# A change to a kernel

A Trainium2 kernel in raw Bass. Each change is traced through the code before it is run; then its result is given, and at the end why.

## The inputs

From the reference program:

~~~python
D_MODEL = 2048
BATCH = 1
SEQ = 256
DEPTH = 1
CHUNK = 64
N_META = 16
LEFT_PAD = CHUNK - N_META
Q_BLOCK = 128
MLA_HEADS = 16
Q_LORA = 512
KV_LORA = 512
QK_NOPE = 128
QK_ROPE = 64
V_HEAD = 128
MLA_WIDTH = MLA_HEADS * V_HEAD
MLA_SCALE = (QK_NOPE + QK_ROPE) ** -0.5
RET_HEADS = 8
RET_DK = 256
RET_DV = 256
RET_WIDTH = RET_HEADS * RET_DV
ROPE_BASE = 10000.0
IN_SIZES = (Q_LORA, KV_LORA, QK_ROPE, RET_HEADS * RET_DK, RET_HEADS * RET_DK, RET_WIDTH, RET_WIDTH, D_MODEL, D_MODEL)
IN_WIDTH = sum(IN_SIZES)
N_GROUPS = 4
EXPERTS_PER_GROUP = 8
N_EXPERTS = N_GROUPS * EXPERTS_PER_GROUP
TOP_K = 2
D_FF_EXPERT = 512
MOE_BLOCK = 128
ALPHA = (2.0 * DEPTH) ** 0.25
BETA = (8.0 * DEPTH) ** -0.25
LN_EPS = 1e-5
kernel_name = 'hybrid_mla_retention_hmoe_deepnorm'
_drawn_inputs = setup_inputs
def setup_inputs(seed: int = 0) -> dict:
    key = jax.random.key(seed)
    ks = jax.random.split(key, 24)
    f32 = jnp.float32
    def nrm(k, shape, scale):
        return jax.random.normal(k, shape, f32) * scale
    return {
        'x': nrm(ks[0], (BATCH, SEQ, D_MODEL), 1.0),
        'meta': nrm(ks[1], (N_META, D_MODEL), 1.0),
        'ln_in_g': 1.0 + nrm(ks[2], (D_MODEL,), 0.02),
        'ln_in_b': nrm(ks[3], (D_MODEL,), 0.02),
        'w_in': nrm(ks[4], (DEPTH, D_MODEL, IN_WIDTH), D_MODEL ** -0.5),
        'w_uq': nrm(ks[5], (DEPTH, Q_LORA, MLA_HEADS * (QK_NOPE + QK_ROPE)), Q_LORA ** -0.5),
        'w_ukv': nrm(ks[6], (DEPTH, KV_LORA, MLA_HEADS * (QK_NOPE + V_HEAD)), KV_LORA ** -0.5),
        'cq_g': 1.0 + nrm(ks[7], (DEPTH, Q_LORA), 0.02),
        'ckv_g': 1.0 + nrm(ks[8], (DEPTH, KV_LORA), 0.02),
        'ret_gn_g': 1.0 + nrm(ks[9], (DEPTH, RET_WIDTH), 0.02),
        'w_pa': nrm(ks[10], (DEPTH, MLA_WIDTH, D_MODEL), BETA * MLA_WIDTH ** -0.5),
        'w_pb': nrm(ks[11], (DEPTH, RET_WIDTH, D_MODEL), BETA * RET_WIDTH ** -0.5),
        'w_out': nrm(ks[12], (DEPTH, D_MODEL, D_MODEL), BETA * D_MODEL ** -0.5),
        'ln1_g': 1.0 + nrm(ks[13], (DEPTH, D_MODEL), 0.02),
        'ln1_b': nrm(ks[14], (DEPTH, D_MODEL), 0.02),
        'w_group': nrm(ks[15], (DEPTH, D_MODEL, N_GROUPS), D_MODEL ** -0.5),
        'b_group': nrm(ks[16], (DEPTH, N_GROUPS), 0.01),
        'w_expert': nrm(ks[17], (DEPTH, D_MODEL, N_EXPERTS), D_MODEL ** -0.5),
        'b_expert': nrm(ks[18], (DEPTH, N_EXPERTS), 0.01),
        'w1': nrm(ks[19], (DEPTH, N_EXPERTS, D_MODEL, D_FF_EXPERT), D_MODEL ** -0.5),
        'w3': nrm(ks[20], (DEPTH, N_EXPERTS, D_MODEL, D_FF_EXPERT), D_MODEL ** -0.5),
        'w2': nrm(ks[21], (DEPTH, N_EXPERTS, D_FF_EXPERT, D_MODEL), BETA * D_FF_EXPERT ** -0.5),
        'ln2_g': 1.0 + nrm(ks[22], (DEPTH, D_MODEL), 0.02),
        'ln2_b': nrm(ks[23], (DEPTH, D_MODEL), 0.02),
    }
def setup_inputs(seed=0):
    import zlib
    import numpy as np
    out = dict(_drawn_inputs(seed))
    spreads = {}
    factors = {'w_uq': 2.671,
     'cq_g': 8.0,
     'ckv_g': 8.0,
     'ret_gn_g': 32.166,
     'b_expert': 16.603,
     'ln2_g': 22.495,
     'ln2_b': 22.981,
     'b_group': 40.806}
    for name, (base, spread) in spreads.items():
        noise = np.random.default_rng([zlib.crc32(name.encode()), seed]).standard_normal(out[name].shape)
        drawn = base * np.exp(spread * noise) if base else spread * noise
        out[name] = __import__('jax').numpy.asarray(drawn.astype(out[name].dtype))
    for name, factor in factors.items():
        out[name] = (out[name] * factor).astype(out[name].dtype)
    return out
~~~

## The kernel

This version passes the check below. Parts that the changes do not touch are left out, as marked.

~~~python
from contextlib import ExitStack
import concourse.bass as bass
from concourse import mybir
F32 = mybir.dt.float32
F32R = mybir.dt.float32r
I32 = mybir.dt.int32
U32 = mybir.dt.uint32
ALU = mybir.AluOpType
ACT = mybir.ActivationFunctionType
AXX = mybir.AxisListType.X
P = 128
D_MODEL = 2048
KD = D_MODEL // P
N_META = 16
SEQ = 256
TT = SEQ // P
# ... lines 17 to 25 left out
H_RET, DK = 8, 256
# ... lines 27 to 32 left out
N_GROUPS, PER_GROUP = 4, 8
N_EXP = N_GROUPS * PER_GROUP
FF = 512
KF = FF // P
SLOTS = 64
# ... lines 38 to 41 left out
HELD = 4
# ... lines 43 to 50 left out
N_GB = N_RET + 16 * RET_PAIRS
N_OUT = N_GB + 32
N_UNITS = N_OUT + 16
def need(eng, sem, value):
    if not isinstance(value, int) or value > 0:
        eng.wait_ge(sem, value)
class Chain:
    def __init__(self, eng, sem):
        self.eng, self.sem, self.count, self.shift = eng, sem, 0, 0
    def after(self, ins):
        ins.then_inc(self.sem, 1)
        self.count += 1
        self.eng.wait_ge(self.sem, self.count + self.shift)
# ... lines 64 to 68 left out
def moe_trunk(nc, ins, out):
# ... lines 70 to 72 left out
    def place(name, shape, at, dtype=F32):
        size = 4
        for s in shape[1:]:
            size *= s
        assert base + at + size <= end, (name, base + at + size, end)
        return nc.alloc_sbuf_tensor_at(name, shape, dtype, offset=base + at)
    def sem(name):
        return ctx.enter_context(nc.semaphore(name))
    with ctx:
# ... lines 82 to 90 left out
        mrg = place("mrg", [P, TT, D_MODEL], 165888)
# ... lines 92 to 131 left out
        K0 = 204800
        ident = place("ident", [P, P], K0)
        rot = place("rot", [P, P], K0 + 512)
        ones = place("ones", [P, P], K0 + 1024)
# ... lines 136 to 147 left out
        bst = place("bst", [P, 3, 4, 6], K0 + 6560)
        mv = place("mv", [P, 3, 2], K0 + 6848)
        var = place("var", [P, 4], K0 + 6880)
        rstd = place("rstd", [P, 4], K0 + 6912)
# ... lines 152 to 155 left out
        gap = place("gap", [P, 1], K0 + 7072 + 512)
        alf = place("alf", [P, P], K0 + 7072)
        ps = ctx.enter_context(nc.psum_tensor("ps", [P, 8, 512], F32))
# ... lines 159 to 164 left out
        s_wused = sem("s_wused")
# ... lines 166 to 230 left out
        SCRATCH_ROWS = 2 * SEQ
        OUTSIDE = 4 * SCRATCH_ROWS
        raw2 = place("raw2", [P, RING2, U], 0)
        wl2 = place("wl2", [P, RING2, U], 0, F32R)
        wh2 = place("wh2", [P, HELD, U], 65536, F32R)
# ... lines 236 to 248 stand in the diff
        M0 = 183296
        ab = place("ab", [P, 2, FF], M0)
        sg = place("sg", [P, 4 * SLOTS], M0 + 4096)
        hv = place("hv", [P, KF, SLOTS], M0 + 5120)
        pg = place("pg", [P, TT, 2 * SLOTS], M0 + 6144, F32R)
        pd = place("pd", [P, TT, 2, 2 * SLOTS], M0 + 7168)
        wdc = place("wdc", [P, TT, 2, 2], M0 + 9216)
        wd = place("wd", [P, TT, N_EXP, 2], M0 + 9248)
        rk_ = place("rk_", [P, TT, N_EXP + 2], M0 + 9760)
        wt = place("wt", [P, TT, N_EXP], M0 + 10048)
        asg = place("asg", [P, TT, N_EXP], M0 + 10304)
        lg = place("lg", [P, TT, N_GROUPS + N_EXP], M0 + 10560)
        r1 = place("r1", [P, TT, N_EXP], M0 + 10848)
        r2 = place("r2", [P, TT, N_EXP], M0 + 11104)
        oh1 = place("oh1", [P, TT, N_EXP], M0 + 11360)
        rs = place("rs", [P, 24], M0 + 11616)
        oh2 = place("oh2", [P, TT, N_EXP], K0 + 4736)
# ... lines 266 to 271 stand in the diff
        order = place("order", [P, N_EXP], K0 + 3840)
        brt = place("brt", [P, N_GROUPS + N_EXP], K0 + 7616)
        nxf = place("nxf", [1, 4], K0 + 5664)
        nxi = place("nxi", [1, 4], K0 + 5696, I32)
        tokm = place("tokm", [P, TT], K0 + 5152)
        beyond = place("beyond", [P, 1], K0 + 5184)
        dest = place("dest", [P, 2], K0 + 5216, U32)
        wsc = place("wsc", [P, 2], K0 + 5248)
        yscr = nc.dram_tensor("yscr", (SCRATCH_ROWS, D_MODEL), F32).ap()
# ... lines 281 to 290 stand in the diff
        s_asg = sem("s_asg")
        s_rank = sem("s_rank")
        s_mxr = sem("s_mxr")
        s_mxt = sem("s_mxt")
        s_nx = sem("s_nx")
# ... lines 296 to 311 left out
        s_xg = sem("s_xg")
# ... lines 313 to 332 left out
            return [*range(4), *range(4, 20)] if first else [*range(-4, 20)]
# ... lines 334 to 346 stand in the diff
                    done(sp, turn, x - RING2)
                sp.dma_start(unit_view(raw2, slot2(x)) if len(src.shape) == 3 else raw2[:, slot2(x), :],
                             src).then_inc(s_raw2[slot2(x)], 16)
# ... lines 350 to 356 left out
            def pair(turn, p, first=False):
                up(turn, 0 if first else -4, w1, 2 * p)
                if not first:
                    down(turn, 0, 2 * p - 1)
                up(turn, 4, w3, 2 * p)
                up(turn, 8, w1, 2 * p + 1)
                down(turn, 12, 2 * p)
                up(turn, 16, w3, 2 * p + 1)
            def one_round(turn):
                pair(turn, 0, first=True)
                with sp.Fori(1, PAIRS) as p:
                    pair(turn + p, p)
                down(turn + PAIRS - 1, 20, N_EXP - 1)
# ... lines 370 to 383 left out
            for t in range(TT):
                sp.wait_ge(s_fin, t + 1)
                sp.dma_start(rows_out[:, t, :], acc[:, t, :]).then_inc(s_res, 16)
            sp.wait_ge(s_res, 16 * TT)
        def stage_constants(pool):
            pool.wait_ge(s_m, 9)
            for dst, src in ((ln1g[:, :], ins["ln1_g"].broadcast_to([P, D_MODEL])),
# ... lines 391 to 394 left out
                             (brt[:, N_GROUPS:], ins["b_expert"].broadcast_to([P, N_EXP])),
# ... lines 396 to 406 stand in the diff
                                        oob_is_err=False).then_inc(s_scat[par], 16)
# ... lines 408 to 412 left out
            pool.wait_ge(s_nx, 1)
            more = pool.value_load(nxi[0:1, 0:1], min_val=0, max_val=ROUNDS - 1)
            with pool.If(more > 0):
                pairs(PAIRS + 1, PAIRS * (more + 1) + 1)
# ... lines 417 to 427 stand in the diff
                act.wait_ge(s_raw2[slot2(x)], landed2(turn, x))
                if isinstance(turn, int) and 24 * turn + x < HELD:
                    act.wait_ge(s_wused, N_UNITS)
                else:
                    done(act, turn, x - HELD)
                nc.scalar.activation(wh2[:, x % HELD, :], raw2[:, slot2(x), :], ACT.Copy).then_inc(s_wh2, 1)
            def gathered(g, par, q):
                act.wait_ge(s_gt, 8 * g + q + 1)
                nc.scalar.activation(xg[:, par, 2 * q:2 * q + 2, :, :],
                                     ps[:, 7 - q % 2, :].rearrange("p (k a c) -> p k a c", k=2, a=2),
                                     ACT.Copy).then_inc(s_xg, 1)
            def copy_up(turn, x, j, v):
                done(act, turn, x)
                need(act, s_hm, j)
                nc.scalar.activation(ab[:, v, :], ps[:, v, :], ACT.Copy).then_inc((s_ac, s_bc)[v], 1)
            def sigmoid(j):
                act.wait_ge(s_hm, j + 1)
                nc.scalar.activation(sg[:, :], ps[:, 6, 0:4 * SLOTS], ACT.Sigmoid).then_inc(s_sg, 1)
            def outputs(turn, x, j, par, before_):
                done(act, turn, x)
# ... lines 448 to 456 stand in the diff
                        copy_up(turn, x, 2 * turn + 1, 1)
                    hi(turn, x + HELD)
                    if k == 0 and not first:
                        sigmoid(2 * turn - 1)
                    if k == 3:
                        copy_up(turn, x, 2 * turn, 0)
                    if k == 7 and not first:
                        outputs(turn, x, 2 * turn - 1, 1, turn - 1)
                    if k == 12:
                        sigmoid(2 * turn)
                    if k == 15:
                        copy_up(turn, x, 2 * turn + 1, 0)
                    if k == 19:
                        outputs(turn, x, 2 * turn, 0, turn)
# ... lines 471 to 480 stand in the diff
                    pair(turn + 2 * i + 1, 1)
# ... lines 482 to 496 stand in the diff
                with act.Fori(0, more) as r:
# ... lines 498 to 537 stand in the diff
                own.after(nc.vector.tensor_reduce(top, values, AXX, ALU.max))
# ... lines 539 to 541 left out
                own.after(nc.vector.tensor_reduce(top, tmp, AXX, ALU.min))
# ... lines 543 to 569 stand in the diff
            own.after(nc.vector.tensor_tensor(rk_[:, :, 0:E], pr, r1[:, :, :], ALU.add))
# ... lines 571 to 576 left out
                                        ALU.is_equal).then_inc(s_pg, 1)
# ... lines 578 to 611 stand in the diff
                ranks = rk_[:, :, bass.ds(2 * p, 2)].unsqueeze(3).broadcast_to([P, TT, 2, 2 * SLOTS])
                nc.vector.tensor_tensor(pd[:, :, :, :], slots, ranks, ALU.is_equal)
                nc.vector.tensor_copy(wdc[:, :, :, :], wd[:, :, bass.ds(2 * p, 2), :]).then_inc(s_pd, 1)
            def hidden(j, par, before_):
# ... lines 616 to 626 left out
                nc.vector.tensor_scalar_mul(hx[:, :, 0:SLOTS], hv[:, :, :], 1.0).then_inc(s_hxh, 1)
                dve.wait_ge(s_hxh, j + 1)
                nc.vector.tensor_tensor(hx[:, :, SLOTS:2 * SLOTS], hv[:, :, :], hx[:, :, 0:SLOTS].bitcast(F32),
                                        ALU.subtract).then_inc(s_hxl, 1)
            def output_rest(j, par):
                dve.wait_ge(s_yc, j + 1)
# ... lines 633 to 644 stand in the diff
                        gather_matrix(turn + 1, 2 * p + 2)
                    if k == 7 and not first:
                        output_rest(2 * turn - 1, 1)
                    if k == 9:
                        select(turn, p)
                    if k == 12:
# ... lines 651 to 666 stand in the diff
                with dve.Fori(0, more) as r:
                    nc.vector.tensor_scalar_add(rk_[:, :, :], rk_[:, :, :], -float(SLOTS)).then_inc(s_next, 1)
# ... lines 669 to 675 left out
            for t in range(TT):
# ... lines 677 to 688 left out
                nc.vector.tensor_scalar_add(var[:, t:t + 1], mv[:, t, 1:2], EPS).then_inc(s_var, 1)
            dve.wait_ge(s_ln2, 32)
            for t in range(TT):
                dve.wait_ge(s_rstd, 2 * RET_PAIRS + 5 + t)
                fin.after(nc.vector.tensor_scalar(acc[:, t, :], acc[:, t, :], mv[:, t, 0:1], rstd[:, t:t + 1],
# ... lines 694 to 720 stand in the diff
                    need(pe, s, v)
                need(pe, s_xg, 8 * g + max(q - 1, 0))
                bank = ps[:, 7 - q % 2, :].rearrange("p (k a h s) -> p k a h s", k=2, a=2, h=2)
                for b in range(2):
                    for h, src in enumerate((xh1, xl1)):
                        for t in range(TT):
                            m = nc.tensor.matmul(bank[:, b, :, h, :], src[:, t, 2 * q + b, :],
                                                 pg[:, t, :].rearrange("p (a s) -> p a s", a=2),
                                                 start=t == 0, stop=t == 1, skip_group_check=True)
                m.then_inc(s_gt, 1)
            def unit(turn, x, pairs_, start, stop):
# ... lines 732 to 737 left out
                for i, (o, s, c) in enumerate(pairs_):
                    st, sp_ = (start and (i == 0 or not one)), (stop and (i == 3 or not one))
                    if raw:
                        m = nc.tensor.matmul(o, s.bitcast(F32), raw2[:, slot2(x), c:c + 512], start=st, stop=sp_,
                                             skip_group_check=True)
                    else:
                        nc.tensor.matmul(o, s, wh2[:, x % HELD, c:c + 512], start=st, stop=False, skip_group_check=True)
                        m = nc.tensor.matmul(o, s, wl2[:, slot2(x), c:c + 512], start=False, stop=sp_,
                                             skip_group_check=True)
# ... lines 747 to 752 left out
            def mix(turn, j, a, *waits):
# ... lines 754 to 763 left out
                for t in range(TT):
# ... lines 765 to 777 stand in the diff
                    if k == 8:
# ... lines 779 to 799 left out
                    if k == 12:
                        mix(turn, j, 0, (s_xg, 8 * (turn + 1) + 4))
# ... lines 802 to 809 stand in the diff
                    pair(turn + 2 * i + 1, 1)
                last = turn + PAIRS - 1
                j = 2 * last + 1
                mix(last, j, 1, (s_xg, 8 * (last + 2)))
                pe.wait_ge(s_hxl, j + 1)
                pe.wait_ge(s_ye[0], last + 1)
# ... lines 816 to 825 stand in the diff
                    one_round(PAIRS * (r + 1))
# ... lines 827 to 877 left out
        def _(act):
            def hi(n, turn=0):
                landed = 16 * (n // RING1 + 1 + turn + more_loads(n))
                act.wait_ge(s_raw[n % RING1], landed)
                need(act, s_wused, n - RING1 + 1 + 4 * turn if n >= RING1 else 0)
                c = 4 * unit_width(n)
                nc.scalar.activation(wh[:, n % RING1, 0:c], raw1[:, n % RING1, 0:c], ACT.Copy).then_inc(s_wh, 1)
# ... lines 885 to 992 left out
            def gates(turn, first=False):
                for k in range(8):
# ... lines 995 to 998 left out
                    if k == 4:
                        act.wait_ge(s_wused, N_GB + 4 + 8 * turn)
# ... lines 1001 to 1007 left out
                gates(i)
# ... lines 1009 to 1017 stand in the diff
            def lo(n, turn=0):
                dve.wait_ge(s_wh, n + 1 + 4 * turn)
                c = 4 * unit_width(n)
                nc.vector.tensor_tensor(wl[:, n % RING1, 0:c], raw1[:, n % RING1, 0:c],
                                        wh[:, n % RING1, 0:c].bitcast(F32), ALU.subtract).then_inc(s_wl, 1)
# ... lines 1023 to 1259 left out
            for b in range(KD):
                dve.wait_ge(s_mth, b + 1)
                nc.vector.tensor_tensor(otl[:, b, :], ps[:, b % 8, 0:SEQ], oth[:, b, :].bitcast(F32),
# ... lines 1263 to 1276 stand in the diff
        def _(pool):
            for dst, src in CONSTS:
                pool.dma_start(dst, src).then_inc(s_const, 16)
            pool.wait_ge(s_half, 1)
            def inverse_roots(count, c0, c1):
                pool.wait_ge(s_var, count)
                nc.gpsimd.tensor_tensor(rstd[:, c0:c1], var[:, c0:c1], half[:, c0:c1], ALU.pow).then_inc(s_rstd, 1)
# ... lines 1284 to 1295 left out
        def _(pe):
# ... lines 1297 to 1582 left out
            for b in range(KD):
                need(pe, s_mtl, b - 7)
                for t in range(TT):
                    m = nc.tensor.transpose(ps[:, b % 8, P * t:P * (t + 1)], mrg[:, t, P * b:P * (b + 1)],
                                            ident[:, :])
# ... lines 1588 to 1595 stand in the diff
                            c = X0 + P * t
                            for q in range(4):
                                for x, (s, w) in enumerate(((hth, alh), (hth, all_), (htl, alh))):
                                    nc.tensor.matmul(ps[:, bank + t, P * q:P * (q + 1)], s[:, 4 * j + q, c:c + P],
                                                     w[:, :], start=q == 0 and x == 0, stop=False,
                                                     skip_group_check=True)
                    n = N_OUT + 4 * j + u
                    pe.wait_ge(s_wl, n + 1)
                    for k in range(4):
                        for t in range(TT):
                            for s, w in ((oth, wh), (oth, wl), (otl, wh)):
                                m = nc.tensor.matmul(ps[:, bank + t, :], s[:, 4 * u + k, P * t:P * (t + 1)],
# ... lines 1608 to 1614 stand in the diff
    f = np.float32
# ... lines 1616 to 1637 left out
    lg = np.log(1.0 - 2.0 ** (-5.0 - np.arange(H_RET)))[None, :, None]
# ... lines 1639 to 1671 left out
~~~

## The check

Each version is built for the chip and then run in the instruction-level simulator with its race detector on. The run must end, and the outputs must be finite and agree with the reference within bounds. A version can fail by a data race, a semaphore race, a deadlock, NaN or inf, wrong values, a read of memory that it has not written, or a refusal by the build. The simulator fills memory that was never written with NaN and refuses most reads of bytes that still belong to an earlier tile.

## Change 1, to the kernel above

~~~diff
--- before.py
+++ after.py
@@ -236,13 +236,21 @@
         xh1 = place("xh1", [P, TT, KD, P], 98304, F32R)
         xl1 = place("xl1", [P, TT, KD, P], 114688, F32R)
         xg = place("xg", [P, 2, KD, 2, 2 * SLOTS], 131072, F32R)
-        h1t = place("h1t", [P, KD, SEQ], 147456)
+        yt = place("yt", [P, KD, SEQ], 49152)
+        bwr = place("bwr", [P, KD, N_GROUPS + N_EXP], 49152)
         acc = place("acc", [P, TT, D_MODEL], 147456)
         hx = place("hx", [P, KF, 2 * SLOTS], 163840, F32R)
         yall = place("yall", [P, 2, D_MODEL], 165888)
         ln1g = place("ln1g", [P, D_MODEL], 183296)
         ln1b = place("ln1b", [P, D_MODEL], 191488)
         wr = place("wr", [P, KD, N_GROUPS + N_EXP], 199680)
+        g1t = place("g1t", [P, KD], 201984)
+        b1t = place("b1t", [P, KD], 202048)
+        gwr = place("gwr", [P, KD, N_GROUPS + N_EXP], 202112)
+        wsum = place("wsum", [P, 2, N_GROUPS + N_EXP], 204416)
+        wsumb = place("wsumb", [P, 2, N_GROUPS + N_EXP], K0 + 3968)
+        lraw = place("lraw", [P, TT, N_GROUPS + N_EXP], K0 + 4256)
+        negmu = place("negmu", [P, TT], K0 + 4576)
         yrow = place("yrow", [P, TT, 2, D_MODEL], 0)
         ln2g = place("ln2g", [P, D_MODEL], 65536)
         ln2b = place("ln2b", [P, D_MODEL], 73728)
@@ -266,6 +274,7 @@
         ohg = place("ohg", [P, TT, N_GROUPS], K0 + 4992)
         eg = place("eg", [P, TT, N_GROUPS], K0 + 5056)
         ex = place("ex", [P, TT, 2], K0 + 5120)
+        gmask = place("gmask", [P, TT, N_GROUPS], K0 + 4608)
         slots2 = place("slots2", [P, 2 * SLOTS], K0 + 2560)
         before = place("before", [P, P], K0 + 3072)
         fold = place("fold", [P, SLOTS], K0 + 3584)
@@ -281,10 +290,14 @@
         s_c2 = sem("s_c2")
         s_tok = sem("s_tok")
         s_h1 = sem("s_h1")
+        s_ws = sem("s_ws")
+        s_wsp = sem("s_wsp")
+        s_wsc = sem("s_wsc")
+        s_co = sem("s_co")
+        s_yt = sem("s_yt")
+        s_ytc = sem("s_ytc")
         s_xh1 = sem("s_xh1")
         s_xl1 = sem("s_xl1")
-        s_h1t = sem("s_h1t")
-        s_h1tc = sem("s_h1tc")
         s_lg = sem("s_lg")
         s_r1 = sem("s_r1")
         s_r2 = sem("s_r2")
@@ -334,13 +347,15 @@
         def step(x, first):
             return x if first and x < 4 else x + 4
         G_AT = (4, 6, 8, 10, 16, 18, 20, 22)
-        G_FIRST = (1, 3, 8, 10, 16, 18, 20, 22)
+        G_FIRST = (8, 9, 10, 11, 16, 18, 20, 22)
         def sync_experts(sp):
             def load(turn, x, src):
                 n = 24 * turn + x if isinstance(turn, int) else None
                 if n is not None and n < RING2:
-                    if n < 4:
+                    if n < 2:
                         sp.wait_ge(s_ob, 2 * RET_PAIRS + 1)
+                    elif n < 4:
+                        sp.wait_ge(s_lg, 1)
                     else:
                         sp.wait_ge(s_wused, N_UNITS)
                 else:
@@ -396,11 +411,14 @@
                              (slots2[:, :], ins["slots"]), (before[:, :], ins["before"]),
                              (fold[:, :], ins["fold"]), (order[:, :], ins["order"])):
                 pool.dma_start(dst, src).then_inc(s_c2, 16)
+            for dst, src in ((g1t, ins["ln1_g"]), (b1t, ins["ln1_b"])):
+                pool.dma_start(dst[:, :], src.rearrange("a (k p) -> p (a k)", p=P),
+                               allow_slow_non_contiguous=True).then_inc(s_c2, 16)
             nc.gpsimd.iota(tokm[:, :], [[P, TT]], -OUTSIDE, 1,
                            allow_small_or_imprecise_dtypes=True).then_inc(s_tok, 1)
         def pool_experts(pool):
             def scatter(filled, par):
-                pool.wait_ge(s_h1, 1)
+                pool.wait_ge(s_h1, TT)
                 pool.wait_ge(s_ye[par], filled)
                 pool.indirect_dma_start(yscr[:, :], bass.IndirectOffsetOnAxis(dest[0:SLOTS, par:par + 1], 0),
                                         yall[0:SLOTS, par, :], None, bounds_check=SCRATCH_ROWS - 1,
@@ -417,11 +435,7 @@
             for par in range(2):
                 pool.wait_ge(s_scat[par], 16 * PAIRS * (more + 1))
             nc.gpsimd.tensor_tensor(marks[:, 5:6], half[:, 0:1], half[:, 0:1], ALU.mult).then_inc(s_all, 1)
-        def scalar_experts(act):
-            act.wait_ge(s_wused, N_UNITS)
-            for b in range(KD):
-                act.wait_ge(s_h1t, b + 1)
-                nc.scalar.activation(h1t[:, b, :], ps[:, b % 8, 0:SEQ], ACT.Copy).then_inc(s_h1tc, 1)
+        def scalar_experts(act, turned):
             def hi(turn, x):
                 if x % 24 in XR:
                     return
@@ -448,9 +462,11 @@
                 need(act, s_scat[par], 16 * before_)
                 nc.scalar.activation(yall[0:SLOTS, par, :].rearrange("p (b c) -> p b c", b=4), ps[0:SLOTS, 2:6, :],
                                      ACT.Copy, scale=wsc[0:SLOTS, par:par + 1]).then_inc(s_yc, 1)
-            def pair(turn, par, first=False):
+            def pair(turn, par, first=False, early=None):
                 for x in body(first):
                     k = step(x, first)
+                    if k == 2 and early:
+                        early()
                     if k == 11:
                         copy_up(turn, x, 2 * turn, 1)
                     if k == 23:
@@ -471,10 +487,11 @@
                     for q in range(8):
                         if k == (G_FIRST if first else G_AT)[q]:
                             gathered(turn + 1, 1 - par, q)
-            def one_round(turn, ready=0):
-                for x in range(ready, HELD):
-                    hi(turn, x)
-                pair(turn, 0, first=True)
+            def one_round(turn, early=None):
+                if not early:
+                    for x in range(HELD):
+                        hi(turn, x)
+                pair(turn, 0, first=True, early=early)
                 pair(turn + 1, 1)
                 with act.Fori(1, PAIRS // 2) as i:
                     pair(turn + 2 * i, 0)
@@ -482,15 +499,24 @@
                 last = turn + PAIRS - 1
                 sigmoid(2 * last + 1)
                 outputs(last, 23, 2 * last + 1, 1, last)
-            for x in range(HELD):
-                hi(0, x)
-            for n in range(2):
-                act.wait_ge(s_r1, n + 1)
-                dst = eg if n == 0 else ex
-                nc.scalar.activation(dst[:, :, :], dst[:, :, :], ACT.Exp).then_inc(s_r2, 1)
-            for q in range(8):
-                gathered(0, 0, q)
-            one_round(0, ready=HELD)
+            def weights_exp():
+                for n in range(2):
+                    act.wait_ge(s_r1, n + 1)
+                    dst = eg if n == 0 else ex
+                    nc.scalar.activation(dst[:, :, :], dst[:, :, :], ACT.Exp).then_inc(s_r2, 1)
+            turned(3)
+            hi(0, 0)
+            hi(0, 1)
+            for t in range(TT):
+                act.wait_ge(s_h1, t + 1)
+                nc.scalar.activation(xh1[:, t, :, :], mrg[:, t, :].rearrange("q (p k) -> q k p", k=KD),
+                                     ACT.Copy).then_inc(s_xh1, 1)
+            for u in range(4):
+                gathered(0, 0, 2 * u)
+                gathered(0, 0, 2 * u + 1)
+                if u < 2:
+                    hi(0, 2 + u)
+            one_round(0, early=weights_exp)
             act.wait_ge(s_nx, 1)
             more = act.value_load(nxi[0:1, 0:1], min_val=0, max_val=ROUNDS - 1)
             with act.If(more > 0):
@@ -498,40 +524,29 @@
                     one_round(PAIRS * (r + 1))
         def vector_experts(dve, own):
             for t in range(TT):
-                if t == 0:
-                    own.after(nc.vector.memset(gap[:, :], 0.0))
                 s = nc.vector.bn_aggr(mv[:, t, :], bst[:, t, :, :].rearrange("p a b -> p (a b)"))
             own.after(s)
             nc.vector.tensor_scalar_add(var[:, 0:2], mv[:, 0:2, 1], EPS).then_inc(s_var, 1)
+            own.after(nc.vector.tensor_scalar_mul(negmu[:, :], mv[:, 0:2, 0], -1.0))
+            dve.wait_ge(s_yt, 4)
+            for t in range(TT):
+                s = nc.vector.scalar_tensor_tensor(mrg[:, t, :], mrg[:, t, :], negmu[:, t:t + 1], ln1g[:, :],
+                                                   ALU.add, ALU.mult)
+            own.after(s)
             dve.wait_ge(s_rstd, 2 * RET_PAIRS + 4)
-            for t in range(TT):
-                s = nc.vector.tensor_scalar(mrg[:, t, :], mrg[:, t, :], mv[:, t, 0:1], rstd[:, t:t + 1],
-                                            ALU.subtract, ALU.mult)
-            own.after(s)
-            dve.wait_ge(s_c2, 160)
-            for t in range(TT):
-                s = nc.vector.tensor_tensor(mrg[:, t, :], mrg[:, t, :], ln1g[:, :], ALU.mult)
-            own.after(s)
-            for t in range(TT):
-                s = nc.vector.tensor_tensor(mrg[:, t, :], mrg[:, t, :], ln1b[:, :], ALU.add)
-            s.then_inc(s_h1, 1)
-            dve.wait_ge(s_h1, 1)
-            dve.wait_ge(s_wused, N_UNITS)
-            h1 = mrg[:, :, :].rearrange("q t (p k) -> q t k p", k=KD)
-            for t in range(TT):
-                nc.vector.tensor_scalar_mul(xh1[:, t, :, :], h1[:, t, :, :], 1.0).then_inc(s_xh1, 1)
-            for t in range(TT):
+            def stream(t):
+                nc.vector.scalar_tensor_tensor(mrg[:, t, :], mrg[:, t, :], rstd[:, t:t + 1], ln1b[:, :], ALU.mult,
+                                               ALU.add).then_inc(s_h1, 1)
+            def stream_rest(t):
                 dve.wait_ge(s_xh1, t + 1)
-                nc.vector.tensor_tensor(xl1[:, t, :, :], h1[:, t, :, :], xh1[:, t, :, :].bitcast(F32),
-                                        ALU.subtract).then_inc(s_xl1, 1)
+                nc.vector.tensor_tensor(xl1[:, t, :, :], mrg[:, t, :].rearrange("q (p k) -> q k p", k=KD),
+                                        xh1[:, t, :, :].bitcast(F32), ALU.subtract).then_inc(s_xl1, 1)
             def lo(turn, x):
                 if x % 24 in XR:
                     return
                 dve.wait_ge(s_wh2, split_units(turn, x) + 1)
                 nc.vector.tensor_tensor(wl2[:, slot2(x), :], raw2[:, slot2(x), :], wh2[:, x % HELD, :].bitcast(F32),
                                         ALU.subtract).then_inc(s_wl2, 1)
-            for x in range(2):
-                lo(0, x)
             def b3(v, n):
                 return v.unsqueeze(2).broadcast_to([P, TT, n])
             def first_max(values, n, oh, tmp, top):
@@ -543,27 +558,27 @@
                 own.after(nc.vector.tensor_tensor(oh, tmp, b3(top, n), ALU.is_equal))
             G, E = N_GROUPS, N_EXP
             dve.wait_ge(s_lg, 1)
-            own.after(nc.vector.tensor_copy(lg[:, :, :], ps[:, 6:8, 0:G + E]))
+            for t in range(TT):
+                s = nc.vector.scalar_tensor_tensor(lraw[:, t, :], wsumb[:, 0, :], negmu[:, t:t + 1],
+                                                   ps[:, t, 0:G + E], ALU.mult, ALU.add)
+            own.after(s)
+            for t in range(TT):
+                s = nc.vector.scalar_tensor_tensor(lg[:, t, :], lraw[:, t, :], rstd[:, t:t + 1], wsumb[:, 1, :],
+                                                   ALU.mult, ALU.add)
+            own.after(s)
             gl, el = lg[:, :, 0:G], lg[:, :, G:G + E]
             own.after(nc.vector.tensor_tensor(r1[:, :, 0:G], gl, brt[:, 0:G].unsqueeze(1).broadcast_to([P, TT, G]), ALU.add))
             first_max(r1[:, :, 0:G], G, ohg[:, :, :], r2[:, :, 0:G], rs[:, 0:2])
-            own.after(nc.vector.tensor_reduce(rs[:, 2:4], gl, AXX, ALU.max))
-            nc.vector.tensor_tensor(eg[:, :, :], gl, b3(rs[:, 2:4], G), ALU.subtract).then_inc(s_r1, 1)
-            dve.wait_ge(s_r2, 1)
-            own.after(nc.vector.tensor_reduce(rs[:, 4:6], eg[:, :, :], AXX, ALU.add))
-            own.after(nc.vector.tensor_tensor(r2[:, :, 0:G], eg[:, :, :], ohg[:, :, :], ALU.mult))
-            own.after(nc.vector.tensor_reduce(rs[:, 6:8], r2[:, :, 0:G], AXX, ALU.add))
-            own.after(nc.vector.reciprocal(rs[:, 4:6], rs[:, 4:6]))
-            own.after(nc.vector.tensor_tensor(rs[:, 6:8], rs[:, 6:8], rs[:, 4:6], ALU.mult))
-            own.after(nc.vector.tensor_scalar(eg[:, :, :], ohg[:, :, :], -1.0, 1e30, ALU.add, ALU.mult))
+            own.after(nc.vector.tensor_scalar(gmask[:, :, :], ohg[:, :, :], -1.0, 1e30, ALU.add, ALU.mult))
             own.after(nc.vector.tensor_tensor(r1[:, :, :], el, brt[:, G:G + E].unsqueeze(1).broadcast_to([P, TT, E]), ALU.add))
             r14 = r1[:, :, :].rearrange("p t (g e) -> p t g e", g=G)
-            own.after(nc.vector.tensor_tensor(r14, r14, eg[:, :, :].unsqueeze(3).broadcast_to([P, TT, G, PER_GROUP]), ALU.add))
+            own.after(nc.vector.tensor_tensor(r14, r14, gmask[:, :, :].unsqueeze(3).broadcast_to([P, TT, G, PER_GROUP]), ALU.add))
             first_max(r1[:, :, :], E, oh1[:, :, :], r2[:, :, :], rs[:, 8:10])
             own.after(nc.vector.scalar_tensor_tensor(r1[:, :, :], oh1[:, :, :], -4e30, r1[:, :, :], ALU.mult, ALU.add))
             first_max(r1[:, :, :], E, oh2[:, :, :], r2[:, :, :], rs[:, 8:10])
             nc.vector.tensor_tensor(asg[:, :, :], oh1[:, :, :], oh2[:, :, :], ALU.add).then_inc(s_asg, 1)
             dve.wait_ge(s_asg, 1)
+            stream(0)
             own.after(nc.vector.tensor_scalar(r1[:, :, :], asg[:, :, :], -1000.0, 1000.0, ALU.mult, ALU.add))
             dve.wait_ge(s_rank, 1)
             pr = ps[:, 6:8, 0:E]
@@ -578,34 +593,45 @@
             gather_matrix(0, 0)
             own.after(nc.vector.scalar_tensor_tensor(r2[:, :, :], pr, 1.0, asg[:, :, :], ALU.add, ALU.mult))
             nc.vector.tensor_reduce(rs[:, 18:19], r2[:, :, :].rearrange("p t e -> p (t e)"), AXX, ALU.max).then_inc(s_mxr, 1)
-            dve.wait_ge(s_mxr, 1)
-            for k, oh in enumerate((oh1, oh2)):
-                own.after(nc.vector.tensor_tensor(r2[:, :, :], oh[:, :, :], el, ALU.mult))
-                own.after(nc.vector.tensor_reduce(rs[:, 10 + 2 * k:12 + 2 * k], r2[:, :, :], AXX, ALU.add))
-            own.after(nc.vector.tensor_tensor(rs[:, 14:16], rs[:, 10:12], rs[:, 12:14], ALU.max))
-            nc.vector.tensor_tensor(ex[:, :, 0], rs[:, 10:12], rs[:, 14:16], ALU.subtract)
-            nc.vector.tensor_tensor(ex[:, :, 1], rs[:, 12:14], rs[:, 14:16], ALU.subtract).then_inc(s_r1, 1)
-            dve.wait_ge(s_mxt, 1)
-            own.after(nc.vector.tensor_reduce(nxf[:, 0:1], ps[0:1, 5, 0:P], AXX, ALU.max))
-            own.after(nc.vector.tensor_scalar(nxf[:, 1:2], nxf[:, 0:1], float(SLOTS), None, ALU.is_gt))
-            own.after(nc.vector.scalar_tensor_tensor(nxf[:, 2:3], nxf[:, 0:1], float(2 * SLOTS), nxf[:, 1:2], ALU.is_gt, ALU.add))
-            own.after(nc.vector.scalar_tensor_tensor(nxf[:, 3:4], nxf[:, 0:1], float(3 * SLOTS), nxf[:, 2:3], ALU.is_gt, ALU.add))
-            nc.vector.tensor_copy(nxi[:, 0:1], nxf[:, 3:4]).then_inc(s_nx, 1)
-            for x in range(2, HELD):
+            stream(1)
+            for t in range(TT):
+                stream_rest(t)
+            for x in range(HELD):
                 lo(0, x)
-            dve.wait_ge(s_r2, 2)
-            own.after(nc.vector.tensor_tensor(rs[:, 16:18], ex[:, :, 0], ex[:, :, 1], ALU.add))
-            own.after(nc.vector.reciprocal(rs[:, 16:18], rs[:, 16:18]))
-            own.after(nc.vector.tensor_tensor(rs[:, 16:18], rs[:, 16:18], rs[:, 6:8], ALU.mult))
-            own.after(nc.vector.tensor_tensor(ex[:, :, :], ex[:, :, :], b3(rs[:, 16:18], 2), ALU.mult))
-            own.after(nc.vector.tensor_tensor(wt[:, :, :], oh1[:, :, :], ex[:, :, 0:1].broadcast_to([P, TT, E]), ALU.mult))
-            own.after(nc.vector.tensor_tensor(r2[:, :, :], oh2[:, :, :], ex[:, :, 1:2].broadcast_to([P, TT, E]), ALU.mult))
-            own.after(nc.vector.tensor_tensor(wd[:, :, :, 0], wt[:, :, :], r2[:, :, :], ALU.add))
-            dve.wait_ge(s_tok, 1)
-            own.after(nc.vector.scalar_tensor_tensor(wd[:, :, :, 1], oh2[:, :, :], float(SEQ),
-                                                     tokm[:, :].unsqueeze(2).broadcast_to([P, TT, E]),
-                                                     ALU.mult, ALU.add))
-            own.after(nc.vector.memset(beyond[:, :], float(OUTSIDE)))
+            def combine_weights():
+                own.after(nc.vector.tensor_reduce(rs[:, 2:4], gl, AXX, ALU.max))
+                nc.vector.tensor_tensor(eg[:, :, :], gl, b3(rs[:, 2:4], G), ALU.subtract).then_inc(s_r1, 1)
+                dve.wait_ge(s_mxr, 1)
+                for k, oh in enumerate((oh1, oh2)):
+                    own.after(nc.vector.tensor_tensor(r2[:, :, :], oh[:, :, :], el, ALU.mult))
+                    own.after(nc.vector.tensor_reduce(rs[:, 10 + 2 * k:12 + 2 * k], r2[:, :, :], AXX, ALU.add))
+                own.after(nc.vector.tensor_tensor(rs[:, 14:16], rs[:, 10:12], rs[:, 12:14], ALU.max))
+                nc.vector.tensor_tensor(ex[:, :, 0], rs[:, 10:12], rs[:, 14:16], ALU.subtract)
+                nc.vector.tensor_tensor(ex[:, :, 1], rs[:, 12:14], rs[:, 14:16], ALU.subtract).then_inc(s_r1, 1)
+                dve.wait_ge(s_mxt, 1)
+                own.after(nc.vector.tensor_reduce(nxf[:, 0:1], ps[0:1, 5, 0:P], AXX, ALU.max))
+                own.after(nc.vector.tensor_scalar(nxf[:, 1:2], nxf[:, 0:1], float(SLOTS), None, ALU.is_gt))
+                own.after(nc.vector.scalar_tensor_tensor(nxf[:, 2:3], nxf[:, 0:1], float(2 * SLOTS), nxf[:, 1:2], ALU.is_gt, ALU.add))
+                own.after(nc.vector.scalar_tensor_tensor(nxf[:, 3:4], nxf[:, 0:1], float(3 * SLOTS), nxf[:, 2:3], ALU.is_gt, ALU.add))
+                nc.vector.tensor_copy(nxi[:, 0:1], nxf[:, 3:4]).then_inc(s_nx, 1)
+                dve.wait_ge(s_r2, 2)
+                own.after(nc.vector.tensor_reduce(rs[:, 4:6], eg[:, :, :], AXX, ALU.add))
+                own.after(nc.vector.tensor_tensor(r2[:, :, 0:G], eg[:, :, :], ohg[:, :, :], ALU.mult))
+                own.after(nc.vector.tensor_reduce(rs[:, 6:8], r2[:, :, 0:G], AXX, ALU.add))
+                own.after(nc.vector.reciprocal(rs[:, 4:6], rs[:, 4:6]))
+                own.after(nc.vector.tensor_tensor(rs[:, 6:8], rs[:, 6:8], rs[:, 4:6], ALU.mult))
+                own.after(nc.vector.tensor_tensor(rs[:, 16:18], ex[:, :, 0], ex[:, :, 1], ALU.add))
+                own.after(nc.vector.reciprocal(rs[:, 16:18], rs[:, 16:18]))
+                own.after(nc.vector.tensor_tensor(rs[:, 16:18], rs[:, 16:18], rs[:, 6:8], ALU.mult))
+                own.after(nc.vector.tensor_tensor(ex[:, :, :], ex[:, :, :], b3(rs[:, 16:18], 2), ALU.mult))
+                own.after(nc.vector.tensor_tensor(wt[:, :, :], oh1[:, :, :], ex[:, :, 0:1].broadcast_to([P, TT, E]), ALU.mult))
+                own.after(nc.vector.tensor_tensor(r2[:, :, :], oh2[:, :, :], ex[:, :, 1:2].broadcast_to([P, TT, E]), ALU.mult))
+                own.after(nc.vector.tensor_tensor(wd[:, :, :, 0], wt[:, :, :], r2[:, :, :], ALU.add))
+                dve.wait_ge(s_tok, 1)
+                own.after(nc.vector.scalar_tensor_tensor(wd[:, :, :, 1], oh2[:, :, :], float(SEQ),
+                                                         tokm[:, :].unsqueeze(2).broadcast_to([P, TT, E]),
+                                                         ALU.mult, ALU.add))
+                own.after(nc.vector.memset(beyond[:, :], float(OUTSIDE)))
             def select(turn, p):
                 need(dve, s_hm, 2 * turn)
                 slots = slots2[:, :].unsqueeze(1).unsqueeze(1).broadcast_to([P, TT, 2, 2 * SLOTS])
@@ -633,12 +659,14 @@
                 y = yall[0:SLOTS, par, :].rearrange("p (b c) -> p b c", b=4)
                 nc.vector.scalar_tensor_tensor(y, ps[SLOTS:P, 2:6, :], wsc[SLOTS:P, par:par + 1], y, ALU.mult,
                                                ALU.add).then_inc(s_ye[par], 1)
-            def pair(turn, p, first=False):
+            def pair(turn, p, first=False, early=None):
                 for x in body(first):
                     k = step(x, first)
-                    if k == 0 and first:
+                    lo(turn, x + HELD)
+                    if k == 1 and early:
+                        early()
+                    if k == 3 and first:
                         gather_matrix(turn + 1, 2 * p + 2)
-                    lo(turn, x + HELD)
                     if k == 0 and not first:
                         hidden(2 * turn - 1, 1, turn - 1)
                     if k == 1 and not first:
@@ -651,16 +679,17 @@
                         hidden(2 * turn, 0, turn)
                     if k == 19:
                         output_rest(2 * turn, 0)
-            def one_round(turn, ready=0):
-                for x in range(ready, HELD):
-                    lo(turn, x)
-                pair(turn, 0, first=True)
+            def one_round(turn, early=None):
+                if not early:
+                    for x in range(HELD):
+                        lo(turn, x)
+                pair(turn, 0, first=True, early=early)
                 with dve.Fori(1, PAIRS) as p:
                     pair(turn + p, p)
                 last = turn + PAIRS - 1
                 hidden(2 * last + 1, 1, last)
                 output_rest(2 * last + 1, 1)
-            one_round(0, ready=HELD)
+            one_round(0, early=combine_weights)
             dve.wait_ge(s_nx, 1)
             more = dve.value_load(nxi[0:1, 0:1], min_val=0, max_val=ROUNDS - 1)
             with dve.If(more > 0):
@@ -694,27 +723,13 @@
                                                   ALU.subtract, ALU.mult))
                 fin.after(nc.vector.tensor_tensor(acc[:, t, :], acc[:, t, :], ln2g[:, :], ALU.mult))
                 nc.vector.tensor_tensor(acc[:, t, :], acc[:, t, :], ln2b[:, :], ALU.add).then_inc(s_fin, 1)
-        def tensor_experts(pe):
-            pe.wait_ge(s_h1, 1)
-            for b in range(KD):
-                need(pe, s_h1tc, b - 7)
-                for t in range(TT):
-                    m = nc.tensor.transpose(ps[:, b % 8, P * t:P * (t + 1)], mrg[:, t, P * b:P * (b + 1)], ident[:, :])
-                m.then_inc(s_h1t, 1)
-            pe.wait_ge(s_c2, 160)
-            pe.wait_ge(s_h1tc, KD)
-            for t in range(TT):
-                for b in range(KD):
-                    m = nc.tensor.matmul(ps[:, 6 + t, 0:N_GROUPS + N_EXP], h1t[:, b, P * t:P * (t + 1)], wr[:, b, :],
-                                         start=b == 0, stop=b == KD - 1)
-            m.then_inc(s_lg, 1)
+        def tensor_experts(pe, turn_stream, logits):
+            turn_stream(3)
+            logits(3)
             pe.wait_ge(s_asg, 1)
             nc.tensor.matmul(ps[:, 6, 0:N_EXP], before[:, :], asg[:, 0, :], start=True, stop=True)
             nc.tensor.matmul(ps[:, 7, 0:N_EXP], ones[:, :], asg[:, 0, :], start=True, stop=False)
             nc.tensor.matmul(ps[:, 7, 0:N_EXP], before[:, :], asg[:, 1, :], start=False, stop=True).then_inc(s_rank, 1)
-            pe.wait_ge(s_mxr, 1)
-            nc.tensor.transpose(ps[0:1, 5, 0:P], rs[:, 18:19], ident[:, :]).then_inc(s_mxt, 1)
-            pe.wait_ge(s_xl1, TT)
             def gather(g, q, *waits):
                 pe.wait_ge(s_pg, g + 1)
                 for s, v in waits:
@@ -765,13 +780,23 @@
                     m = nc.tensor.matmul(ps[:, 7, 0:2], pd[:, t, a, :], wdc[:, t, a, :], start=t == 0, stop=t == 1,
                                          skip_group_check=True)
                 m.then_inc(s_hm, 1)
-            def pair(turn, par, first=False):
+            def pair(turn, par, first=False, early=False):
                 for x in body(first):
                     k = step(x, first)
                     j = 2 * turn
+                    if early and k < 4:
+                        gather(0, 2 * k)
+                        gather(0, 2 * k + 1)
+                        pe.wait_ge(s_xg, 2 * k + 2)
+                    elif k == 0:
+                        pe.wait_ge(s_xg, 8 * turn + 8)
                     if k == 0:
-                        pe.wait_ge(s_xg, 8 * turn + 8)
                         need(pe, s_ac, j)
+                    if early and k == 8:
+                        pe.wait_ge(s_mxr, 1)
+                        nc.tensor.transpose(ps[0:1, 5, 0:P], rs[:, 18:19], ident[:, :]).then_inc(s_mxt, 1)
+                    if k == 16 and early:
+                        pe.wait_ge(s_nx, 1)
                     if k == 4:
                         pe.wait_ge(s_hxl, j)
                         pe.wait_ge(s_ye[0], turn)
@@ -802,8 +827,8 @@
                     for q in range(8):
                         if k == (G_FIRST if first else G_AT)[q]:
                             gather(turn + 1, q, *([(s_hp, j if q < 2 else j + 1)] if q in (0, 1, 4, 5) else []))
-            def one_round(turn):
-                pair(turn, 0, first=True)
+            def one_round(turn, early=False):
+                pair(turn, 0, first=True, early=early)
                 pair(turn + 1, 1)
                 with pe.Fori(1, PAIRS // 2) as i:
                     pair(turn + 2 * i, 0)
@@ -816,10 +841,8 @@
                 for c in range(KF):
                     down(last, 20 + c, c)
                 pe.wait_ge(s_ye[1], last + 1)
-            for q in range(8):
-                gather(0, q)
-            pe.wait_ge(s_nx, 1)
-            one_round(0)
+            pe.wait_ge(s_xl1, TT)
+            one_round(0, early=True)
             more = pe.value_load(nxi[0:1, 0:1], min_val=0, max_val=ROUNDS - 1)
             with pe.If(more > 0):
                 with pe.Fori(0, more) as r:
@@ -1009,9 +1032,17 @@
             for b in range(KD):
                 act.wait_ge(s_mt, b + 1)
                 nc.scalar.activation(oth[:, b, :], ps[:, b % 8, 0:SEQ], ACT.Copy).then_inc(s_mth, 1)
-            for k in range(14):
-                hi(N_OUT + k + 2)
-            scalar_experts(act)
+            def turned(j):
+                act.wait_ge(s_yt, j + 1)
+                nc.scalar.activation(yt[:, 4 * j:4 * j + 4, :],
+                                     ps[:, 2 * j:2 * j + 2, :].rearrange("p b (k q) -> p (b k) q", k=2),
+                                     ACT.Copy).then_inc(s_ytc, 1)
+            for k in range(16):
+                if k < 14:
+                    hi(N_OUT + k + 2)
+                if k in (5, 9, 13):
+                    turned(k // 4 - 1)
+            scalar_experts(act, turned)
         @block.vector
         def _(dve):
             own = Chain(dve, s_dve)
@@ -1263,14 +1294,31 @@
                                         ALU.subtract).then_inc(s_mtl, 1)
             def copy_out(j):
                 dve.wait_ge(s_wused, N_OUT + 4 * (j + 1))
-                b = 2 * (j % 4)
-                own.after(nc.vector.tensor_copy(mrg[:, :, 512 * j:512 * (j + 1)], ps[:, b:b + 2, :]))
                 for t in range(TT):
-                    nc.vector.bn_stats(bst[:, t, j, :], mrg[:, t, 512 * j:512 * (j + 1)])
+                    nc.vector.tensor_copy(mrg[:, t, 512 * j:512 * (j + 1)], ps[:, 2 * j + t, :]).then_inc(s_co, 1)
+                for t in range(TT):
+                    dve.wait_ge(s_co, 2 * j + t + 1)
+                    s = nc.vector.bn_stats(bst[:, t, j, :], mrg[:, t, 512 * j:512 * (j + 1)])
+                own.after(s)
+            def router_sums():
+                G = N_GROUPS + N_EXP
+                dve.wait_ge(s_c2, 16 * 12)
+                nc.vector.tensor_tensor(gwr[:, :, :], wr[:, :, :], g1t[:, :].unsqueeze(2).broadcast_to([P, KD, G]), ALU.mult)
+                own.after(nc.vector.tensor_tensor(bwr[:, :, :], wr[:, :, :],
+                                                  b1t[:, :].unsqueeze(2).broadcast_to([P, KD, G]), ALU.mult))
+                nc.vector.tensor_reduce(wsum[:, 0, :], gwr[:, :, :].rearrange("p k n -> p n k"), AXX, ALU.add)
+                nc.vector.tensor_reduce(wsum[:, 1, :], bwr[:, :, :].rearrange("p k n -> p n k"), AXX,
+                                        ALU.add).then_inc(s_ws, 1)
             for k in range(14):
                 lo(N_OUT + k + 2)
                 if k % 4 == 0 and k:
                     copy_out(k // 4 - 1)
+                if k == 2:
+                    router_sums()
+                if k == 6:
+                    dve.wait_ge(s_wsp, 1)
+                    nc.vector.tensor_copy(wsumb[:, :, :], ps[:, 7, 0:2 * (N_GROUPS + N_EXP)].rearrange(
+                        "p (a n) -> p a n", a=2)).then_inc(s_wsc, 1)
             copy_out(3)
             vector_experts(dve, own)
         @block.gpsimd
@@ -1588,8 +1636,25 @@
                 m.then_inc(s_mt, 1)
             pe.wait_ge(s_mtl, KD)
             pe.wait_ge(s_alh, 2)
+            def turn_stream(j):
+                for t in range(TT):
+                    pe.wait_ge(s_co, 2 * j + t + 1)
+                    for b in range(4):
+                        m = nc.tensor.transpose(ps[:, 2 * j + b // 2, SEQ * (b % 2) + P * t:SEQ * (b % 2) + P * (t + 1)],
+                                                mrg[:, t, 512 * j + P * b:512 * j + P * (b + 1)], ident[:, :])
+                m.then_inc(s_yt, 1)
+            def logits(j):
+                pe.wait_ge(s_ytc, j + 1)
+                for t in range(TT):
+                    for b in range(4 * j, 4 * j + 4):
+                        m = nc.tensor.matmul(ps[:, t, 0:N_GROUPS + N_EXP], yt[:, b, P * t:P * (t + 1)], gwr[:, b, :],
+                                             start=b == 0, stop=b == KD - 1, skip_group_check=True)
+                if j == 3:
+                    m.then_inc(s_lg, 1)
             for j in range(4):
                 bank = 2 * j
+                if j == 3:
+                    pe.wait_ge(s_wsc, 1)
                 for u in range(4):
                     if u == 0:
                         for t in range(TT):
@@ -1608,7 +1673,16 @@
                                                      w[:, n % RING1, 512 * k:512 * (k + 1)], start=False,
                                                      stop=u == 3 and k == 3, skip_group_check=True)
                     m.then_inc(s_wused, 1)
-            tensor_experts(pe)
+                    if j == 1 and u == 0:
+                        pe.wait_ge(s_ws, 1)
+                        nc.tensor.matmul(ps[:, 7, 0:2 * (N_GROUPS + N_EXP)], ones[:, :],
+                                         wsum[:, :, :].rearrange("p a n -> p (a n)"), start=True,
+                                         stop=True).then_inc(s_wsp, 1)
+                    if j and u == 1:
+                        turn_stream(j - 1)
+                    if j and u == 2:
+                        logits(j - 1)
+            tensor_experts(pe, turn_stream, logits)
 _INS = ['x', 'meta', 'ln_in_g', 'ln_in_b', 'w_in', 'w_uq', 'w_ukv', 'cq_g', 'ckv_g', 'ret_gn_g', 'w_pa', 'w_pb',
         'w_out', 'ln1_g', 'ln1_b', 'w_group', 'b_group', 'w_expert', 'b_expert', 'w1', 'w3', 'w2', 'ln2_g', 'ln2_b']
 def tables(np):
~~~

### Trace

1. The diff in order.
   - Buffers: `h1t` goes. `yt` and `bwr` are placed at 49152, `g1t`, `b1t`, `gwr` and `wsum` at 201984 to 204704, and `wsumb`, `lraw`, `negmu` and `gmask` in the K0 area. `ln1g`, `ln1b` and the M0 block keep their addresses.
   - Semaphores: `s_ws`, `s_wsp`, `s_wsc`, `s_co`, `s_yt`, `s_ytc` are new; `s_h1t` and `s_h1tc` go.
   - Sync: loads 2 and 3 wait for `s_lg`. `G_FIRST` changes.
   - Pool: two more constant DMAs on `s_c2`; the scatter waits `s_h1` for TT.
   - Scalar: `turned`, `xh1` copies and `weights_exp` inside the first pair.
   - Vector: logits corrected from raw sums, normalisation moved to `stream(t)` after routing, combine weights moved into the first pair.
   - Tensor: transposes and logits interleaved with the output projection, gathers moved into the first pair, `s_mxt` at k == 8.
   - `copy_out` split per t with `s_co`; `router_sums` added.

2. New space. `wr` holds 16*36*4 = 2304 bytes, 199680 to 201984. `g1t` ends at 202048, `b1t` at 202112, `gwr` at 204416, and `wsum` (288 bytes) at 204704, below K0 = 204800. These are disjoint. Earlier tenants are declared in left-out lines.

3. Constants. Can `dve.wait_ge(s_c2, 16 * 12)` be met? The old full count was 160, ten DMAs. Two more make 192, so the count is the full total, and `ln1g`, `ln1b`, `wr`, `g1t` and `b1t` have landed.

4. `bwr` and `yt` share 49152. The reductions reading `bwr` end with `.then_inc(s_ws, 1)`. PE waits `s_ws` at j=1, u=0, and `turn_stream(0)` comes at j=1, u=1. ACT writes `yt` only after `s_yt` 1. That orders the two tenants. `yt` spans 16384 bytes to 65536, and the changed waits keep loads 2 and 3 until `s_lg`, after the last read of `yt`. `slot2` is in a left-out line; the split waits agree with those two loads using that range.

5. PSUM. For j=0 the projection uses banks 0 and 1. `copy_out(0)` raises `s_co` to 1 and 2, and `turn_stream(0)` waits for 1 and 2 before writing them. `turned(0)` evacuates them, then `logits(0)` waits `s_ytc` 1 and accumulates in banks 0 and 1 at columns 0 to 35. Middle trip j=2: banks 4 and 5, waits of 5 and 6. Last j=3: banks 6 and 7, waits of 7 and 8. Logits always go to banks 0 and 1 with start only at b=0, and no later transpose writes those banks. The router sum in bank 7 is copied before `pe.wait_ge(s_wsc, 1)` lets j=3 begin. No conflict there.

6. Could these waits form a cycle? ACT at k=5 has issued `hi(N_OUT+7)` and waits `s_yt` 1. PE needs units up to N_OUT+5 and `s_co` 2. DVE performs `copy_out(0)` at k=4 after `lo(N_OUT+6)`, whose `hi` is already issued. The chain ends. DVE at k=6 waits `s_wsp`, given after unit N_OUT+4, also reachable. At the tail, `turned(3)` needs `copy_out(3)`, which depends only on the last unit.

7. The corrected logits. `negmu` is -mean. `lraw = wsumb[:,0]*negmu + ps` gives the centred product with g folded in; multiplying by `rstd` and adding `wsumb[:,1]` gives the logits. DVE waits `s_rstd` before this. Each instruction has at most one PSUM input, so the Trainium skill's PSUM limit for VectorE is kept.

8. The moved normalisation. `stream(0)` is `scalar_tensor_tensor(mrg[:, t, :], mrg[:, t, :], rstd[:, t:t + 1], ln1b[:, :], ALU.mult, ALU.add)`, and now stands after `dve.wait_ge(s_asg, 1)`. Do the bytes of `ln1b` still hold the bias then? `ln1b` is [P, 2048] fp32 at 191488, so it spans 191488 to 199680. M0 is 183296, so M0+8192 = 191488 is its first byte.

9. Tenants of the M0 block written before `stream(0)`:
   - `asg` at M0+10304 = 193600, columns 528 to 591 of `ln1b`.
   - `lg` at M0+10560 = 193856, 288 bytes, columns 592 to 663.
   - `r1` at M0+10848 = 194144, columns 664 to 727.
   - `r2` at columns 728 to 791, `oh1` at 792 to 855, `rs` from 856.
   In the old order both uses of `ln1g` and `ln1b` ended before `lg` was written, so the overlay was harmless. The new order writes `lg`, `r1`, `r2`, `oh1`, `rs`, `asg` first and reads `ln1b` afterwards. No line reloads `ln1b` between. The suspicion stands on every schedule: all are DVE instructions in this order, most with `own.after`, so it is not an unordered access.

10. What values arrive? `gmask` is `(ohg - 1) * 1e30`: 0 for the chosen group and -1e30 for the other three. It is added into `r1`, then the first winner receives -4e30. At `stream(0)`, `r1` for t=0 has 24 of 32 entries near -1e30, and similarly for t=1. Thus `mrg[:, 0, 664:728]` receives about 48 entries of -1e30, plus the -4e30 ones. `stream(1)` comes after `r1` was rewritten with rank data and takes smaller wrong values.

11. Follow them. `xh1` and `xl1` carry 1e30 values, finite in fp32. The gather multiplies them by 0 or 1. The up projections use weights of scale 2048**-0.5, about 0.022, so sums over some 50 such entries are about 1e29 in size. The gated product of w1 and w3 sides is then about 1e58 wherever the w1 side is positive, beyond fp32's roughly 3.4e38. `hv` becomes inf. The printed split `hv - hx` then makes inf - inf, NaN, in the low half. The lines forming `hv` are left out, but the reference is a gated product and the w3 value is about as large.

12. Could another outcome be met earlier? The overlaid bytes were all written, by the bias DMA or by DVE, so no unwritten NaN is read. These are fixed-address allocations in raw Bass whose overlays are deliberate. A refusal for foreign data is possible.

13. Remaining places. `scatter` and the first `outputs` write `yall` over `mrg` only at k=19, and PE has waited `s_xl1` TT before the first pair, so the last `mrg` reads are finished. `s_nx` at k == 16 follows `s_mxt` at k == 8, and DVE reaches that wait at its k == 1, before its first `hidden`. No cycle appears.

14. Weighing: the certain fault is `stream` reading `ln1b` after the routing temporaries have overwritten it. Mask values of 1e30 enter the activations and should overflow in the expert gate product. The forecast is inf or NaN on the way, with plain wrong values as the next likely form.

Verdict before the run: it produces NaN or inf (chance of passing: 3 in 100).

### Result

The version failed with a data race.

~~~text
PsumBankConflict: PSUM bank conflict (core 0): PE WRITE(ps) and the earlier DVE READ(ps) both use PSUM bank 1, partitions 0-31, and nothing orders them: the earlier instruction is DVE instruction #615 and engine PE is only synchronized with DVE instructions through #614.
Prior Instruction I-4429 : DVE TensorCopy out=[dt.float32@mrg_58_set+2048:[[4096, 128], [1, 512]]] in=[dt.float32@ps_set+512:[[4096, 128], [1, 512]]]  update:S[s_co]++1
Current Instruction I-10061 :  PE Matmult out=[dt.float32@ps_set+512:[[4096, 128], [1, 128]]] in=[dt.float32@ident_96_set:[[128, 128], [1, 128]], dt.float32@mrg_58_set+256:[[4096, 128], [1, 128]]] start_tensor_calc=True stop_tensor_calc=True is_transpose=True tile_size=(128, 128) tile_position=(0, 0) 
~~~

## Trying a fix

PE instruction I-10061 is the transpose of `mrg` column 256 for t=0, b=2. It writes bank 1. I-4429 is the DVE copy of bank 1 for t=1, which raises `s_co` to 2. The new `turn_stream` waits for only 1 before its t=0 transposes, but their b=2 and b=3 already use bank `2 * j + 1`. Step 5 missed that interleaving. All four `turn_stream` calls share it, so both copies must be counted before any transpose, one wait above the t loop. A second fault, found in steps 8 to 11, lies behind it: `stream` reads `ln1b` after `lg`, `r1`, `r2`, `oh1`, `rs` and `asg` overwrite it. Both stream calls must precede the first of those writes. Standing before the `s_lg` wait, they need no new space.

~~~diff
--- before.py
+++ after.py
@@ -558,4 +558,6 @@
                 own.after(nc.vector.tensor_tensor(oh, tmp, b3(top, n), ALU.is_equal))
             G, E = N_GROUPS, N_EXP
+            for t in range(TT):
+                stream(t)
             dve.wait_ge(s_lg, 1)
             for t in range(TT):
@@ -579,5 +581,4 @@
             nc.vector.tensor_tensor(asg[:, :, :], oh1[:, :, :], oh2[:, :, :], ALU.add).then_inc(s_asg, 1)
             dve.wait_ge(s_asg, 1)
-            stream(0)
             own.after(nc.vector.tensor_scalar(r1[:, :, :], asg[:, :, :], -1000.0, 1000.0, ALU.mult, ALU.add))
             dve.wait_ge(s_rank, 1)
@@ -594,5 +595,4 @@
             own.after(nc.vector.scalar_tensor_tensor(r2[:, :, :], pr, 1.0, asg[:, :, :], ALU.add, ALU.mult))
             nc.vector.tensor_reduce(rs[:, 18:19], r2[:, :, :].rearrange("p t e -> p (t e)"), AXX, ALU.max).then_inc(s_mxr, 1)
-            stream(1)
             for t in range(TT):
                 stream_rest(t)
@@ -1638,6 +1638,6 @@
             pe.wait_ge(s_alh, 2)
             def turn_stream(j):
+                pe.wait_ge(s_co, 2 * j + TT)
                 for t in range(TT):
-                    pe.wait_ge(s_co, 2 * j + t + 1)
                     for b in range(4):
                         m = nc.tensor.transpose(ps[:, 2 * j + b // 2, SEQ * (b % 2) + P * t:SEQ * (b % 2) + P * (t + 1)],
~~~

The wait now covers both bank copies, and neither copy needs anything from this call's transposes, so no cycle arises. The streams follow `s_yt` 4, so the last transposes have read `mrg`, and `s_rstd`; their bias reads end before `lg` is written. `s_h1` still reaches TT. What remains is risk from left-out lines: earlier tenants of `gwr`, `yt` or the K0 placements, and the order inside the first pair, which the first failure may have hidden. Chance of passing: 77 in 100.

The patched version passed the check.

The run confirms that the two changes together pass; the patched version was not run on a chip. The patch cures the bank fault. Neither part was tested alone, so the run does not prove the move of `stream`. "Both stream calls must precede the first of those writes" is too strong: placing `ln1b` or the temporaries elsewhere would also do. "Both copies must be counted before any transpose" is too strong as well: at t=0 the transposes with b=0 and b=1 write bank `2 * j` alone, so the wait for the second copy is needed only before b=2. Given up are the overlap of t=0 transposes with the second copy, and the change's normalisation after routing.

## Why change 1 failed

The Trainium skill's page "PSUM — Partial Sum Buffer" says that a TensorE write together with a VectorE access in one bank and quadrant raises `PSUM_COLLISION`. A chip is exposed too, and here the transposed data can also overwrite projection results not yet copied. Before the change the transposes began after `pe.wait_ge(s_h1, 1)`, and `s_h1` rose only after every `copy_out`.

The trace in hindsight. Step 5 went wrong. It read "`turn_stream(0)` waits for 1 and 2 before writing them" and closed with "No conflict there", treating two waits inside a loop as if both preceded every write. It never expanded `2 * j + b // 2` within one t. Its middle trip listed the waits 5 and 6 without pairing each with the banks written after it; at j=2, t=0, wait 5 covers bank 4 while bank 5 is written.

Steps 8 and 9 found a second fault, which the patched version removes by moving both `stream` calls ahead of the routing temporaries. No run reached it alone, so the inf and NaN of step 11 are not shown by a run. Step 14 ranked that later fault first because step 5 had closed the earlier one.

Step 4's use of `slot2` rested on an inference, not on a printed line. Step 13 named `scatter` as a writer of `yall`; the printed `scatter` reads `yall` and writes `yscr`, which does not change that step's conclusion.

To carry over. When a per-half semaphore wait sits inside a loop that reuses PSUM banks, list for each trip every bank written between that wait and the next, and check that the count reached covers the last earlier access of each one by another engine.
